# A change to a kernel

A Trainium2 kernel in raw Bass. Each change is traced through the code before it is run; then its result is given, and at the end why.

## The inputs

From the reference program:

~~~python
D_MODEL = 1024
BATCH = 1
SEQ = 256
DEPTH = 1
HEAD_DIM = 64
FOX_HEADS = 8
MOBA_HEADS = 8
FOX_WIDTH = FOX_HEADS * HEAD_DIM
MOBA_WIDTH = MOBA_HEADS * HEAD_DIM
MIX_WIDTH = FOX_WIDTH + MOBA_WIDTH
IN_WIDTH = 4 * FOX_WIDTH + FOX_HEADS + 4 * MOBA_WIDTH
FOX_Q_BLOCK = 128
MOBA_BLOCK = 256
MOBA_TOPK = 3
MOBA_Q_CHUNK = 16
RMS_EPS = 1e-6
kernel_name = "hybrid_fox_moba_block"
_drawn_inputs = setup_inputs
def setup_inputs(seed: int = 0) -> dict:
    key = jax.random.key(seed)
    kx, k1, k2, k3, k4, k5 = jax.random.split(key, 6)
    x = jax.random.normal(kx, (BATCH, SEQ, D_MODEL), jnp.float32)
    norm_pre_g = 1.0 + 0.02 * jax.random.normal(k1, (DEPTH, D_MODEL), jnp.float32)
    w_in = jax.random.normal(k2, (DEPTH, D_MODEL, IN_WIDTH), jnp.float32) * D_MODEL ** -0.5
    fox_forget_b = jax.random.uniform(k3, (DEPTH, FOX_HEADS), jnp.float32, minval=1.0, maxval=5.0)
    w_out = jax.random.normal(k4, (DEPTH, MIX_WIDTH, D_MODEL), jnp.float32) * MIX_WIDTH ** -0.5
    norm_post_g = 1.0 + 0.02 * jax.random.normal(k5, (DEPTH, D_MODEL), jnp.float32)
    return {"x": x, "norm_pre_g": norm_pre_g, "w_in": w_in, "fox_forget_b": fox_forget_b,
            "w_out": w_out, "norm_post_g": norm_post_g}
def setup_inputs(seed=0):
    import zlib
    import numpy as np
    out = dict(_drawn_inputs(seed))
    spreads = {}
    factors = {}
    for name, (base, spread) in spreads.items():
        noise = np.random.default_rng([zlib.crc32(name.encode()), seed]).standard_normal(out[name].shape)
        drawn = base * np.exp(spread * noise) if base else spread * noise
        out[name] = __import__('jax').numpy.asarray(drawn.astype(out[name].dtype))
    for name, factor in factors.items():
        out[name] = (out[name] * factor).astype(out[name].dtype)
    return out
~~~

## The kernel

This version passes the check below. Parts that the changes do not touch are left out, as marked.

~~~python
from contextlib import ExitStack
import concourse.bass as bass
from concourse import mybir
F32 = mybir.dt.float32
F32R = mybir.dt.float32r
ALU = mybir.AluOpType
ACT = mybir.ActivationFunctionType
P = 128
SEQ = 256
D_MODEL = 1024
HEAD_DIM = 64
HEADS = 8
KT = D_MODEL // P
TT = SEQ // P
PAIRS = 2 * HEADS // 2
# ... lines 16 to 22 stand in the diff
RING = 4
OUT_OWN = 4
EPS = 1e-6
# ... lines 26 to 54 stand in the diff
        v_pair = sb("v_pair", [P, 2, 2 * TT, P], F32R)
        q_hi = sb("q_hi", [P, 2, SEQ], F32R)
        q_lo = sb("q_lo", [P, 2, SEQ], F32R)
        k_wide = [sb(f"k_wide_{n}", [P, 2, SEQ], F32R) for n in PARTS]
        bias = sb("bias", [P, 2, NB])
        logits = sb("logits", [P, 2, NB])
        probs = sb("probs", [P, 2, NB])
        p_t0 = [sb(f"p_t0_{n}", [P, 2, SEQ], F32R) for n in PARTS]
        p_t1 = [sb(f"p_t1_{n}", [P, 2, P], F32R) for n in PARTS]
        gate = sb("gate", [P, PAIRS, SEQ])
        y32 = sb("y32", [P, SEQ])
        ident = sb("ident", [P, P])
# ... lines 67 to 69 left out
        slope_col = sb("slope_col", [P, HEADS])
        rrow = sb("rrow", [P, SEQ])
        row_ssq = sb("row_ssq", [P, TT])
        ms = sb("ms", [P, TT])
        root = sb("root", [P, TT])
        rstd = sb("rstd", [P, TT])
        newton = sb("newton", [P, 2, TT])
        neg_max = sb("neg_max", [P, 4])
        row_sum = sb("row_sum", [P, 4])
        row_inv = sb("row_inv", [P, 4])
        out_sq = sb("out_sq", [P, 5])
# ... lines 81 to 97 stand in the diff
        pt1_ps = bank[5][:, 0:2 * P].rearrange("p (a n) -> p a n", a=2)
        pv_ps = bank[6][:, :].rearrange("p (a n) -> p a n", a=2)
        out_groups = [(0, slice(0, HALF), bank[7][:, :]), (0, slice(HALF, D_MODEL), bank[0][:, :]),
# ... lines 101 to 126 stand in the diff
        s_gmul, s_gate = sem("gate_products"), sem("gates_ready")
        s_qhi, s_qlo = sem("q_hi"), sem("q_lo")
        s_khi, s_klo = sem("k_hi"), sem("k_lo")
        s_qk = sem("scores_ready")
        s_bias = sem("bias_ready")
        s_logits = sem("logits_ready")
        s_exp = sem("exp_done")
# ... lines 134 to 137 left out
        s_y, s_yhi, s_ylo = sem("y_ready"), sem("y_hi"), sem("y_lo")
        s_group = sem("out_group")
        s_osq, s_oms, s_oroot = sem("out_squares"), sem("out_mean_square"), sem("out_root")
        s_ypost, s_yscaled = sem("y_post_ready"), sem("y_post_scaled")
        s_fin = [[sem(f"fin_ready{t}{c}") for c in range(2)] for t in range(TT)]
        s_stored = sem("stored")
# ... lines 144 to 167 stand in the diff
                if u % 2 and 0 <= j < OUT_OWN:
                    if j > 1:
                        sp.wait_ge(s_olo, j - 1)
                    sp.dma_start(raw_out[:, j % 2, :], w_out[j]).then_inc(s_raw_out_in[j % 2], 16)
# ... lines 172 to 178 stand in the diff
                sp.dma_start(v_pair[:, (i - 1) % 2, :, :].bitcast(F32),
                             v[:, :, (i - 1) * P:i * P].bitcast(F32)).then_inc(s_vpair_in[(i - 1) % 2], 16)
                for u in range(QK_0 + 6 + 2 * i, QK_0 + 8 + 2 * i):
                    if u < UNITS:
# ... lines 183 to 189 stand in the diff
                sp.wait_ge(s_fin[t][c], 1)
                sp.dma_start(out[t, :, c * HALF:(c + 1) * HALF],
                             x_nat[:, t, c * HALF:(c + 1) * HALF]).then_inc(s_stored, 16)
            sp.wait_ge(s_stored, 16 * 2 * TT)
        @block.gpsimd
        def _(pool):
            done = [0]
            def link(ins):
                done[0] += 1
                ins.then_inc(s_pool, 1)
                pool.wait_ge(s_pool, done[0])
            pool.memset(ones[:, :], 1.0).then_inc(s_ones, 1)
            link(pool.memset(ident[:, :], 0.0))
            pool.affine_select(out=ident[:, :], in_=ident[:, :], compare_op=ALU.not_equal, fill=1.0,
                               base=0, pattern=[[-1, P]], channel_multiplier=1).then_inc(s_const, 1)
            for part in k_wide:
                pool.memset(part[:, :, :].bitcast(F32), 0.0).then_inc(s_const, 1)
            pool.memset(ones_row, 1.0).then_inc(s_const, 1)
# ... lines 208 to 210 left out
            pool.iota(dist[:, P:NB], pattern=[[1, SEQ]], base=-P, channel_multiplier=-1,
                      allow_small_or_imprecise_dtypes=True).then_inc(s_pool, 1)
            for n in range(HEADS):
                pool.memset(slope_col[:, n:n + 1], 2.0 ** (-8.0 * (n + 1) / HEADS) / SCALE).then_inc(s_pool, 1)
            done[0] += 3 + HEADS
            pool.wait_ge(s_pool, done[0])
            for m in (causal, dist):
                for lo, hi, base in ((0, P, 0), (P, NB, P)):
                    pool.affine_select(out=m[:, lo:hi], in_=m[:, lo:hi], compare_op=ALU.is_ge, fill=MASKED,
                                       base=base, pattern=[[-1, hi - lo]], channel_multiplier=1).then_inc(s_pool, 1)
                    done[0] += 1
            def fox_bias(i):
                for lo, hi in ((0, P), (P, NB)):
                    last = pool.tensor_tensor(bias[:, :, lo:hi], decay[:, bass.ds(2 * i, 2), 0:hi - lo],
                                              causal[:, lo:hi].unsqueeze(1).to_broadcast((P, 2, hi - lo)), ALU.add)
                    if lo == 0:
                        last.then_inc(s_bias, 1)
                last.then_inc(s_bias, 1)
            def moba_bias(i):
                for lo, hi in ((0, P), (P, NB)):
                    pool.tensor_tensor(bias[:, :, lo:hi],
                                       dist[:, lo:hi].unsqueeze(1).to_broadcast((P, 2, hi - lo)),
                                       slope_col[:, bass.ds(2 * i - HEADS, 2)].unsqueeze(2).to_broadcast((P, 2, hi - lo)),
                                       ALU.mult).then_inc(s_bias, 1)
            def norm_probs(i):
                pool.wait_ge(s_inv, i + 1)
                for t, (lo, hi) in enumerate(((0, P), (P, NB))):
                    pool.tensor_tensor(probs[:, :, lo:hi], probs[:, :, lo:hi],
                                       row_inv[:, t::2].unsqueeze(2).to_broadcast((P, 2, hi - lo)),
                                       ALU.mult).then_inc(s_norm, 1)
            def y_low(i):
                pool.wait_ge(s_yhi, i + 1)
                pool.tensor_tensor(y[1][:, bass.ds(i, 1), :], y32[:, :].unsqueeze(1),
                                   y[0][:, bass.ds(i, 1), :].bitcast(F32), ALU.subtract).then_inc(s_ylo, 1)
            pool.wait_ge(s_pool, done[0])
            pool.wait_ge(s_decay_in, 16)
# ... lines 247 to 263 left out
            pool.wait_ge(s_xnat_in, 16)
            pool.wait_ge(s_ypost, 2)
            pool.wait_ge(s_rstd, 2)
            pool.tensor_tensor(y_post[:, 0, HALF:], y_post[:, 0, HALF:], rstd[:, 0:1].to_broadcast((P, HALF)),
                               ALU.mult).then_inc(s_yscaled, 1)
            pool.wait_ge(s_yscaled, 1)
# ... lines 270 to 342 stand in the diff
                nc.scalar.activation(p_t0[0][:, :, :], pt0_ps, ACT.Copy).then_inc(s_pthi, 1)
                nc.scalar.activation(p_t1[0][:, :, :], pt1_ps, ACT.Copy).then_inc(s_pthi, 1)
            def exps(i):
                for a in range(2):
                    act.wait_ge(s_logits, 4 * i + 2 * a + 2)
                    for t, (lo, hi) in enumerate(((0, P), (P, NB))):
                        c = 2 * a + t
                        nc.scalar.activation(probs[:, a, lo:hi], logits[:, a, lo:hi], ACT.Exp,
                                             bias=neg_max[:, c:c + 1], scale=-1.0,
                                             accum_out=row_sum[:, c:c + 1]).then_inc(s_exp, 1)
            def y_high(i):
                act.wait_ge(s_y, 2 * i + 2)
                nc.scalar.activation(y[0][:, bass.ds(i, 1), :], y32[:, :].unsqueeze(1), ACT.Copy).then_inc(s_yhi, 1)
            def query_high(i, b):
                act.wait_ge(s_used, QK_0 + 1 + 2 * i)
                nc.scalar.activation(q_hi[:, b, :], bank[0][:, 0:SEQ], ACT.Copy).then_inc(s_qhi, 1)
            def key_high(i):
                act.wait_ge(s_used, QK_0 + 2 + 2 * i)
                for a, own in enumerate(head_rows):
                    nc.scalar.activation(k_wide[0][own, a, :], bank[1][own, 0:SEQ], ACT.Copy).then_inc(s_khi, 1)
# ... lines 363 to 365 left out
            def attend(i, b, n, first=0, fresh=False):
                unit_high((2 * b + 2) % RING, n, 2 * i + QK_0 - 1)
# ... lines 368 to 389 left out
            unit_high(2, 16 * (UNITS // RING + 1), UNITS - 1)
            y_high(PAIRS - 3)
            probs_high(PAIRS - 2)
            unit_high(3, 16 * (UNITS // RING + 1), UNITS)
# ... lines 394 to 397 left out
            nc.scalar.activation(junk[:, 0, 0:1], rstd[:, 0:1], ACT.Sqrt).then_inc(s_table, 1)
            act.wait_ge(s_table, 2)
            for n, (t, cols, group) in enumerate(out_groups):
                act.wait_ge(s_group, n + 1)
                nc.scalar.activation(junk[:, t, cols], group, ACT.Square, accum_out=out_sq[:, n:n + 1]).then_inc(s_osq, 1)
                if cols.stop == D_MODEL:
                    act.wait_ge(s_oms, t + 1)
                    nc.scalar.activation(root[:, t:t + 1], ms[:, t:t + 1], ACT.Sqrt).then_inc(s_oroot, 1)
            act.wait_ge(s_fin[TT - 1][1], 1)
            act.dma_start(out[TT - 1, :, HALF:], x_nat[:, TT - 1, HALF:]).then_inc(s_stored, 16)
        @block.vector
        def _(dve):
            done = [0]
            def link(ins):
# ... lines 412 to 441 stand in the diff
            inv, step = newton[:, 0, :], newton[:, 1, :]
            link(nc.vector.reciprocal(inv, root[:, :]))
            link(nc.vector.tensor_tensor(step, inv, inv, ALU.mult))
            link(nc.vector.tensor_tensor(step, step, ms[:, :], ALU.mult))
            link(nc.vector.tensor_scalar(step, step, -0.5, 1.5, ALU.mult, ALU.add))
            nc.vector.tensor_tensor(rstd[:, :], inv, step, ALU.mult).then_inc(s_rstd, 1)
            dve.wait_ge(s_rstd, 1)
# ... lines 449 to 481 stand in the diff
                                        ALU.subtract).then_inc(s_olo, 1)
            def gate_round(r):
                for s in range(RING):
                    unit_low((s + 2) % RING, r * RING + s + 3)
                    u = r * RING + s
# ... lines 487 to 497 stand in the diff
                        nc.vector.tensor_tensor(h[1][:, part, :], h32[:, part, :], h[0][:, part, :].bitcast(F32),
                                                ALU.subtract).then_inc(s_hlo, 1)
                    if s % 2:
                        out_unit_low(r * 2 - V_UNITS // 2 + s // 2)
            gate_round(V_UNITS // RING)
            gate_round(V_UNITS // RING + 1)
# ... lines 504 to 506 left out
            def probs_low(i, scored=None):
                for n, (dst, src) in enumerate(((p_t0, pt0_ps), (p_t1, pt1_ps))):
# ... lines 509 to 511 left out
                    nc.vector.tensor_tensor(dst[1][:, :, :], src, dst[0][:, :, :].bitcast(F32),
                                            ALU.subtract).then_inc(s_ptlo, 1)
            def row_logits(i, a):
                for t, (lo, hi, ps) in enumerate(((0, P, s0_ps), (P, NB, s1_ps))):
                    c = 2 * a + t
                    nc.vector.tensor_tensor_reduce(out=logits[:, a, lo:hi], in0=ps[:, a, :], in1=bias[:, a, lo:hi],
                                                   scale=-SCALE, scalar=3.0e38, op0=ALU.add, op1=ALU.min,
# ... lines 519 to 522 left out
            def query_low(i, b):
                dve.wait_ge(s_qhi, i + 1)
                nc.vector.tensor_tensor(q_lo[:, b, :], bank[0][:, 0:SEQ], q_hi[:, b, :].bitcast(F32),
                                        ALU.subtract).then_inc(s_qlo, 1)
            def key_low(i):
                dve.wait_ge(s_khi, 2 * i + 2)
                for a, own in enumerate(head_rows):
                    nc.vector.tensor_tensor(k_wide[1][own, a, :], bank[1][own, 0:SEQ],
                                            k_wide[0][own, a, :].bitcast(F32), ALU.subtract).then_inc(s_klo, 1)
            def gated(i):
                dve.wait_ge(s_pv, i + 1)
                for a in range(2):
                    rows = slice(a * HEAD_DIM, (a + 1) * HEAD_DIM)
                    nc.vector.tensor_tensor(y32[rows, :].unsqueeze(1), pv_ps[rows, a:a + 1, :],
                                            gate[rows, bass.ds(i, 1), :], ALU.mult).then_inc(s_y, 1)
# ... lines 538 to 581 left out
            def times_g(n):
                t, cols, group = out_groups[n]
                dve.wait_ge(s_osq, n + 1)
                nc.vector.tensor_tensor(y_post[:, t, cols], group, gpost_row[:, cols], ALU.mult).then_inc(s_ypost, 1)
            def out_rstd(t, groups):
                r, a, m = newton[:, 0, t:t + 1], newton[:, 1, t:t + 1], ms[:, t:t + 1]
                for n in groups:
                    dve.wait_ge(s_osq, n + 1)
                    if n == groups[0]:
                        ins = nc.vector.tensor_scalar(m, out_sq[:, n:n + 1], 1.0 / D_MODEL, EPS, ALU.mult, ALU.add)
                    else:
                        ins = nc.vector.scalar_tensor_tensor(out=m, in0=out_sq[:, n:n + 1], scalar=1.0 / D_MODEL,
# ... lines 594 to 596 left out
                ins.then_inc(s_oms, 1)
# ... lines 598 to 601 left out
                link(nc.vector.reciprocal(r, root[:, t:t + 1]))
                link(nc.vector.scalar_tensor_tensor(out=a, in0=r, scalar=a, in1=r, op0=ALU.mult, op1=ALU.mult))
                nc.vector.scalar_tensor_tensor(out=rstd[:, t:t + 1], in0=a, scalar=1.5, in1=r, op0=ALU.add,
                                               op1=ALU.mult).then_inc(s_rstd, 1)
                dve.wait_ge(s_rstd, t + 2)
            def residual(t, c, groups):
                dve.wait_ge(s_ypost, groups)
                cols = slice(c * HALF, (c + 1) * HALF)
                nc.vector.scalar_tensor_tensor(out=x_nat[:, t, cols], in0=y_post[:, t, cols], scalar=rstd[:, t:t + 1],
                                               in1=x_nat[:, t, cols], op0=ALU.mult, op1=ALU.add).then_inc(s_fin[t][c], 1)
# ... lines 612 to 620 left out
        def _(pe):
            def products(dst, stationary, moving, count):
                n = 0
                for j in range(count):
                    for a, b in PASSES:
                        n += 1
# ... lines 627 to 669 stand in the diff
                last = nc.tensor.matmul(rrow_ps[:, t * P:(t + 1) * P], ones[:, :], diag[:, t, :], start=True, stop=True)
            last.then_inc(s_rbc, 1)
            for u in range(6, V_UNITS):
                value_unit(u)
            def column_unit(dst, s, x_parts):
                last = products(dst[:, 0:SEQ], lambda a, j: w[a][:, s, j * P:(j + 1) * P],
                                lambda b, j: x_parts[b][:, j, :], KT)
                last.then_inc(s_used, 1)
            def gate_unit(s, u):
                pe.wait_ge(s_lo, u + 1)
                column_unit(bank[s % 2], s, xg)
            pe.wait_ge(s_rrow, 1)
            for s in range(RING):
# ... lines 683 to 688 stand in the diff
                    gate_unit(s, r * RING + s)
            def scores(i, b):
                pe.wait_ge(s_qhi, i + 1)
                pe.wait_ge(s_qlo, i + 1)
                pe.wait_ge(s_khi, 2 * i + 2)
                pe.wait_ge(s_klo, 2 * i + 2)
                for dst, rows, keys in ((s0_ps, slice(0, P), P), (s1_ps, slice(P, SEQ), SEQ)):
                    nc.tensor.matmul(dst, q_hi[:, b, rows], k_wide[0][:, :, 0:keys], start=True, stop=False)
                    nc.tensor.matmul(dst, q_hi[:, b, rows], k_wide[1][:, :, 0:keys], start=False, stop=False)
                    last = nc.tensor.matmul(dst, q_lo[:, b, rows], k_wide[0][:, :, 0:keys], start=False, stop=True)
                last.then_inc(s_qk, 1)
            def transposes(i):
                pe.wait_ge(s_norm, 2 * i + 2)
                for a in range(2):
                    nc.tensor.transpose(pt0_ps[:, a, 0:P], probs[:, a, 0:P], ident[:, :])
                    nc.tensor.transpose(pt0_ps[:, a, P:SEQ], probs[:, a, P:2 * P], ident[:, :])
                    last = nc.tensor.transpose(pt1_ps[:, a, :], probs[:, a, 2 * P:3 * P], ident[:, :])
                last.then_inc(s_pt, 1)
            def values(i, b, loads):
                pe.wait_ge(s_vpair_in[b], 16 * loads)
                pe.wait_ge(s_ptlo, 2 * i + 2)
                order = [(0, PASSES[0])] + [(1, x) for x in PASSES] + [(0, x) for x in PASSES[1:]]
                for n, (t, (x, z)) in enumerate(order):
                    dst = pv_ps if t == 0 else pv_ps[:, :, P:SEQ]
                    last = nc.tensor.matmul(dst, v_pair[:, b, x * TT + t, :], (p_t0, p_t1)[t][z][:, :, :],
                                            start=n == 0, stop=n == len(order) - 1)
                last.then_inc(s_pv, 1)
            def query(i, b):
                pe.wait_ge(s_lo, QK_0 + 1 + 2 * i)
                column_unit(bank[0], 2 * b, h)
            def key(i, b):
                pe.wait_ge(s_lo, QK_0 + 2 + 2 * i)
# ... lines 721 to 747 left out
            def out_part(g, pairs):
                t, cols, dst = out_groups[g]
                for p in pairs:
                    for a, b in PASSES:
                        wide = wo[b][:, p, cols] if p < OUT_OWN else w[b][:, p - OUT_OWN, cols]
                        last = nc.tensor.matmul(dst, y[a][:, p, t * P:(t + 1) * P], wide,
# ... lines 754 to 756 left out
            pe.wait_ge(s_olo, OUT_OWN)
            pe.wait_ge(s_ylo, OUT_OWN)
# ... lines 759 to 764 left out
            pe.wait_ge(s_lo, UNITS + 2)
# ... lines 766 to 778 left out
            pe.wait_ge(s_lo, UNITS + 4)
            pe.wait_ge(s_ylo, PAIRS)
            for g, first in enumerate((6, 6, 4, 4, 4)):
                out_part(g, range(first, PAIRS)).then_inc(s_group, 1)
def kernel(**inputs):
    import numpy as np
    import concourse.bacc as bacc
    from concourse.bass_utils import run_bass_kernel_spmd
    x = np.asarray(inputs["x"])[0]
    w_in = np.asarray(inputs["w_in"])[0]
    group = HEADS * HEAD_DIM
    names = ["qa", "ka", "va", "ga", "fa", "qb", "kb", "vb", "gb"]
    widths = [group] * 4 + [HEADS] + [group] * 4
    starts = np.cumsum([0] + widths)
# ... lines 793 to 813 stand in the diff
    arrays = {n: np.ascontiguousarray(a) for n, a in arrays.items()}
    nc = bacc.Bacc("TRN2", target_bir_lowering=False, num_devices=1)
    aps = {n: nc.dram_tensor("in_" + n, a.shape, mybir.dt.from_np(a.dtype), kind="ExternalInput").ap()
           for n, a in arrays.items()}
    aps["out"] = nc.dram_tensor("out_0", (TT, P, D_MODEL), F32, kind="ExternalOutput").ap()
    hybrid_layer(nc, **aps)
    result = run_bass_kernel_spmd(nc, [{"in_" + n: a for n, a in arrays.items()}], core_ids=[0])
    return result.results[0]["out_0"].reshape(1, SEQ, D_MODEL)
~~~

## The check

Each version is built for the chip and then run in the instruction-level simulator with its race detector on. The run must end, and the outputs must be finite and agree with the reference within bounds. A version can fail by a data race, a semaphore race, a deadlock, NaN or inf, wrong values, a read of memory that it has not written, or a refusal by the build. The simulator fills memory that was never written with NaN and refuses most reads of bytes that still belong to an earlier tile.

## Change 1, to the kernel above

~~~diff
--- before.py
+++ after.py
@@ -16,7 +16,11 @@
 FOX_PAIRS = HEADS // 2
 HALF = D_MODEL // 2
 UNIT = 1024
-V_UNITS = PAIRS * P * D_MODEL // (P * UNIT)
+V_UNITS = KT
+V_WIDTH = D_MODEL + HEADS
+V_GROUPS = 3
+GROUP = V_WIDTH // V_GROUPS
+PIECED = 2
 G_UNITS, QK_UNITS = PAIRS, 2 * PAIRS
 UNITS = V_UNITS + G_UNITS + QK_UNITS
 QK_0 = V_UNITS + G_UNITS
@@ -26,29 +30,29 @@
 SCALE = HEAD_DIM ** -0.5
 MASKED = -1e32
 PARTS = ("hi", "lo")
-X_LOADS = 4
-WARM_UP = 8
+X_LOADS = ((0, 1), (1, 2), (2, 4), (4, 6), (6, 8))
+WARM_UP = 12
 N_CONST = 4
 PASSES = ((0, 0), (0, 1), (1, 0))
+V_PASSES = ((0, 0), (1, 0), (0, 1))
 NB = P + SEQ
-def hybrid_layer(nc, xt, x, g_pre, w_units, w_f, f_bias, w_out, g_post, out):
+def hybrid_layer(nc, xt, x, w_v, w_units, f_bias, w_out, g_post, out):
     ctx = ExitStack()
     def sb(name, shape, dt=F32):
         return ctx.enter_context(nc.sbuf_tensor(name, shape, dt))
     def sem(name):
         return ctx.enter_context(nc.semaphore(name))
     with ctx:
-        x_t = sb("x_t", [P, KT, SEQ])
+        x_t = sb("x_t", [P, KT, SEQ + 1])
         xg = [sb(f"xg_{n}", [P, KT, SEQ], F32R) for n in PARTS]
         h32 = sb("h32", [P, KT, SEQ])
         h = [sb(f"h_{n}", [P, KT, SEQ], F32R) for n in PARTS]
         squares = sb("squares", [P, KT, SEQ])
-        gpre_col = sb("gpre_col", [P, KT])
         gpost_row = sb("gpost_row", [P, D_MODEL])
-        wf = sb("wf", [P, KT, HEADS])
-        fb_col = sb("fb_col", [HEADS, 1])
-        raw = sb("raw", [P, RING, UNIT])
-        w = [sb(f"w_{n}", [P, RING, UNIT], F32R) for n in PARTS]
+        fb_row = sb("fb_row", [P, HEADS])
+        forget = sb("forget", [P, 4, TT, HEADS])
+        raw = sb("raw", [P, RING, V_WIDTH])
+        w = [sb(f"w_{n}", [P, RING, V_WIDTH], F32R) for n in PARTS]
         raw_out = sb("raw_out", [P, 2, UNIT])
         wo = [sb(f"wo_{n}", [P, OUT_OWN, D_MODEL], F32R) for n in PARTS]
         v = sb("v", [P, 2 * TT, D_MODEL], F32R)
@@ -81,17 +85,16 @@
         y = xg
         diag = bias[:, 0, 0:SEQ].rearrange("p (t n) -> p t n", t=TT)
         decay = squares
-        x_nat = x_t[:, :, :].rearrange("p a b -> p (a b)").rearrange("p (t d) -> p t d", t=TT)
-        fz = logits[0:HEADS, :, :].rearrange("p a n -> p (a n)").rearrange("p (a n) -> p a n", n=SEQ)
+        x_nat = x_t[:, :, :].rearrange("p a b -> p (a b)")[:, 0:TT * D_MODEL].rearrange("p (t d) -> p t d", t=TT)
+        decay_row = logits[0:HEADS, 0, 0:SEQ]
         ones_row = probs[0:HEADS, 0, 0:SEQ]
-        f_neg = probs[0:HEADS, 1, 0:SEQ]
         junk = squares[:, :, :].rearrange("p a b -> p (a b)").rearrange("p (t d) -> p t d", t=TT)
         x_rows = h32[:, :, :].rearrange("p a b -> p (a b)").rearrange("p (t d) -> p t d", t=TT)
         y_post = x_rows
         decay_dram = nc.dram_tensor("decay_rows_scratch", (HEADS, SEQ), F32, kind="Internal").ap()
         bank = [ctx.enter_context(nc.psum_tensor(f"bank{b}", [P, HALF], F32)) for b in range(8)]
-        v_banks = [[bank[2], bank[3]], [bank[4], bank[5]]]
-        warm_ps, rrow_ps, f_ps = bank[6], bank[1], bank[7]
+        v_banks = [[bank[2 + V_GROUPS * t + c][:, 0:GROUP] for c in range(V_GROUPS)] for t in range(TT)]
+        warm_ps, rrow_ps, f_ps = bank[0], bank[1], bank[2]
         s0_ps = bank[2][:, 0:2 * P].rearrange("p (a n) -> p a n", a=2)
         s1_ps = bank[3][:, :].rearrange("p (a n) -> p a n", a=2)
         pt0_ps = bank[4][:, :].rearrange("p (a n) -> p a n", a=2)
@@ -101,26 +104,26 @@
                       (1, slice(0, HALF), bank[1][:, :]), (1, slice(HALF, HALF + SEQ), bank[2][:, 0:SEQ]),
                       (1, slice(HALF + SEQ, D_MODEL), bank[3][:, 0:SEQ])]
         head_rows = [slice(0, HEAD_DIM), slice(HEAD_DIM, P)]
-        s_g_in, s_wf_in, s_fb_in = sem("g_pre_in"), sem("w_f_in"), sem("f_bias_in")
-        s_x_in = [sem(f"x_in{c}") for c in range(X_LOADS)]
+        s_fb_in = sem("f_bias_in")
+        s_x_in = [sem(f"x_in{c}") for c in range(len(X_LOADS))]
         s_gpost_in, s_xnat_in = sem("gpost_in"), sem("x_nat_in")
         s_raw_in = [sem(f"raw_in{s}") for s in range(RING)]
-        s_raw_half = sem("unit_0_first_half_in")
+        s_piece_in = [[sem(f"unit_{u}_piece_{c}_in") for c in range(V_GROUPS - 1)] for u in range(PIECED)]
         s_raw_out_in = [sem(f"raw_out_in{s}") for s in range(2)]
         s_vpair_in = [sem(f"v_pair_in{s}") for s in range(2)]
         s_hi, s_lo = sem("unit_hi"), sem("unit_lo")
-        s_half_hi, s_half_lo = sem("unit_0_half_hi"), sem("unit_0_half_lo")
+        s_piece_hi, s_piece_lo = sem("unit_piece_hi"), sem("unit_piece_lo")
         s_used = sem("unit_used")
         s_ohi, s_olo = sem("out_unit_hi"), sem("out_unit_lo")
         s_pool, s_dve = sem("pool_chain"), sem("dve_chain")
         s_ones, s_const = sem("ones"), sem("constants")
         s_xghi, s_xglo = sem("xg_hi"), sem("xg_lo")
         s_table = sem("activation_table")
-        s_wfg, s_f = sem("wfg_ready"), sem("f_ready")
         s_xrows_in, s_ssq = sem("x_rows_in"), sem("row_squares")
         s_ms, s_root, s_rstd = sem("mean_square"), sem("root_ready"), sem("rstd_ready")
         s_diag, s_rbc, s_rrow = sem("diag_ready"), sem("rstd_broadcast"), sem("rrow_ready")
         s_fabs, s_fexp, s_fln = sem("f_abs"), sem("f_exp"), sem("f_ln")
+        s_flog, s_ftr = sem("log_forget"), sem("log_forget_transposed")
         s_decay, s_decay_st, s_decay_in = sem("decay_rows"), sem("decay_stored"), sem("decay_in")
         s_h32, s_hhi, s_hlo = sem("h32_ready"), sem("h_hi"), sem("h_lo")
         s_vhi, s_vlo = sem("v_hi"), sem("v_lo")
@@ -144,24 +147,28 @@
         block = ctx.enter_context(nc.Block())
         @block.sync
         def _(sp):
-            n = KT // X_LOADS
-            sp.dma_start(gpre_col[:, :], g_pre).then_inc(s_g_in, 16)
-            for c in range(X_LOADS):
-                sp.dma_start(x_t[:, n * c:n * c + n, :], xt[:, n * c:n * c + n, :]).then_inc(s_x_in[c], 16)
-                if c == 0:
-                    sp.dma_start(wf[:, :, :], w_f).then_inc(s_wf_in, 16)
-                    sp.dma_start(raw[:, c, 0:HALF], w_units[c, :, 0:HALF]).then_inc(s_raw_half, 16)
-                if c == 0:
-                    sp.dma_start(raw[:, c, HALF:], w_units[c, :, HALF:]).then_inc(s_raw_in[c], 16)
-                else:
-                    sp.dma_start(raw[:, c, :], w_units[c]).then_inc(s_raw_in[c], 16)
-            sp.dma_start(x_rows, x).then_inc(s_xrows_in, 16)
-            sp.dma_start(fb_col[:, :], f_bias).then_inc(s_fb_in, 16)
+            def load_x(c):
+                lo, hi = X_LOADS[c]
+                sp.dma_start(x_t[:, lo:hi, :], xt[:, lo:hi, :]).then_inc(s_x_in[c], 16)
+            for u in range(PIECED):
+                load_x(u)
+                for c in range(V_GROUPS):
+                    part = slice(c * GROUP, (c + 1) * GROUP)
+                    landed = s_piece_in[u][c] if c < V_GROUPS - 1 else s_raw_in[u]
+                    sp.dma_start(raw[:, u, part], w_v[u, :, part]).then_inc(landed, 16)
+            for u in range(PIECED, RING):
+                load_x(u)
+                sp.dma_start(raw[:, u, :], w_v[u]).then_inc(s_raw_in[u], 16)
+            load_x(RING)
             def load_unit(r, s):
                 sp.wait_ge(s_lo, r * RING + s + 1 - RING)
-                sp.dma_start(raw[:, s, :], w_units[r * RING + s]).then_inc(s_raw_in[s], 16)
-            for s in range(RING):
-                load_unit(1, s)
+                sp.dma_start(raw[:, s, 0:UNIT], w_units[r * RING + s - V_UNITS]).then_inc(s_raw_in[s], 16)
+            for u in range(RING, V_UNITS):
+                sp.wait_ge(s_lo, u + 1 - RING)
+                sp.dma_start(raw[:, u % RING, :], w_v[u]).then_inc(s_raw_in[u % RING], 16)
+                if u == RING:
+                    sp.dma_start(x_rows, x).then_inc(s_xrows_in, 16)
+                    sp.dma_start(fb_row[:, :], f_bias[0:1, :].to_broadcast((P, HEADS))).then_inc(s_fb_in, 16)
             for u in range(V_UNITS, QK_0 + RING):
                 load_unit(u // RING, u % RING)
                 j = (u - V_UNITS - 3) // 2
@@ -172,7 +179,7 @@
             sp.dma_start(gpost_row[:, :], g_post[0:1, :].to_broadcast((P, D_MODEL))).then_inc(s_gpost_in, 16)
             for s in range(RING):
                 load_unit(QK_0 // RING + 1, s)
-            sp.wait_ge(s_vlo, 2 * TT)
+            sp.wait_ge(s_vlo, V_GROUPS * TT)
             for i in range(1, PAIRS + 1):
                 if i > 2:
                     sp.wait_ge(s_pv, i - 2)
@@ -183,7 +190,7 @@
                         load_unit(u // RING, u % RING)
                     elif u < UNITS + RING:
                         sp.wait_ge(s_lo, u + 1 - RING)
-                        sp.dma_start(raw[:, u % RING, :], w_out[OUT_OWN + u - UNITS]).then_inc(s_raw_in[u % RING], 16)
+                        sp.dma_start(raw[:, u % RING, 0:UNIT], w_out[OUT_OWN + u - UNITS]).then_inc(s_raw_in[u % RING], 16)
             sp.wait_ge(s_h32, KT)
             sp.dma_start(x_nat, x).then_inc(s_xnat_in, 16)
             for t, c in ((0, 0), (0, 1), (1, 0)):
@@ -270,73 +277,78 @@
             pool.tensor_tensor(x_nat[:, 0, HALF:], x_nat[:, 0, HALF:], y_post[:, 0, HALF:], ALU.add).then_inc(s_fin[0][1], 1)
         @block.scalar
         def _(act):
-            def unit_high(s, n, used=None):
+            def unit_high(s, n, used=None, width=UNIT):
                 act.wait_ge(s_raw_in[s], n)
                 if used is not None:
                     act.wait_ge(s_used, used)
-                nc.scalar.activation(w[0][:, s, :], raw[:, s, :], ACT.Copy).then_inc(s_hi, 1)
+                nc.scalar.activation(w[0][:, s, 0:width], raw[:, s, 0:width], ACT.Copy).then_inc(s_hi, 1)
             def out_unit_high(j):
                 act.wait_ge(s_raw_out_in[j % 2], 16 * (j // 2 + 1))
                 nc.scalar.activation(wo[0][:, j, :], raw_out[:, j % 2, :], ACT.Copy).then_inc(s_ohi, 1)
             act.wait_ge(s_ones, 1)
             nc.scalar.activation(root[:, 0:1], ones[:, 0:1], ACT.Sqrt).then_inc(s_table, 1)
-            act.wait_ge(s_g_in, 16)
-            n = KT // X_LOADS
             def row_squares(t):
                 nc.scalar.activation(junk[:, t, :], x_rows[:, t, :], ACT.Square,
                                      accum_out=row_ssq[:, t:t + 1]).then_inc(s_ssq, 1)
-            for c in range(X_LOADS):
+            def x_high(j):
+                nc.scalar.activation(xg[0][:, j, :], x_t[:, j, 0:SEQ], ACT.Copy,
+                                     scale=x_t[:, j, SEQ:SEQ + 1]).then_inc(s_xghi, 1)
+            for c, (lo, hi) in enumerate(X_LOADS):
                 act.wait_ge(s_x_in[c], 16)
-                for j in range(n * c, n * c + n):
-                    nc.scalar.activation(xg[0][:, j, :], x_t[:, j, :], ACT.Copy,
-                                         scale=gpre_col[:, j:j + 1]).then_inc(s_xghi, 1)
-                if c == 0:
-                    act.wait_ge(s_raw_half, 16)
-                    nc.scalar.activation(w[0][:, 0, 0:HALF], raw[:, 0, 0:HALF], ACT.Copy).then_inc(s_half_hi, 1)
-                    act.wait_ge(s_raw_in[0], 16)
-                    nc.scalar.activation(w[0][:, 0, HALF:], raw[:, 0, HALF:], ACT.Copy).then_inc(s_hi, 1)
-                else:
-                    unit_high(c, 16)
+                for j in range(lo, hi):
+                    x_high(j)
+                if c < PIECED:
+                    for g in range(V_GROUPS):
+                        part = slice(g * GROUP, (g + 1) * GROUP)
+                        act.wait_ge(s_piece_in[c][g] if g < V_GROUPS - 1 else s_raw_in[c], 16)
+                        nc.scalar.activation(w[0][:, c, part], raw[:, c, part],
+                                             ACT.Copy).then_inc(s_piece_hi if g < V_GROUPS - 1 else s_hi, 1)
+                elif c < RING:
+                    unit_high(c, 16, width=V_WIDTH)
+            unit_high(0, 32, 1, V_WIDTH)
             act.wait_ge(s_xrows_in, 16)
             row_squares(0)
-            unit_high(0, 32, 1)
             row_squares(1)
-            unit_high(1, 32, 2)
+            unit_high(1, 32, 2, V_WIDTH)
             act.wait_ge(s_ms, 1)
             act.wait_ge(s_table, 1)
             nc.scalar.activation(root[:, :], ms[:, :], ACT.Sqrt).then_inc(s_root, 1)
-            unit_high(2, 32, 3)
+            unit_high(2, 32, 3, V_WIDTH)
             act.preload_act_table_set("natural_log_exp_and_others")
-            def value_high(c):
-                act.wait_ge(s_used, 4 * c + 4)
-                act.wait_ge(s_rstd, 1)
-                for t in range(TT):
-                    nc.scalar.activation(v[:, t, c * HALF:(c + 1) * HALF], v_banks[c][t][:, :], ACT.Copy,
-                                         scale=rstd[:, t:t + 1]).then_inc(s_vhi, 1)
-            unit_high(3, 32, 4)
-            value_high(0)
+            unit_high(3, 32, 4, V_WIDTH)
             unit_high(0, 48, 5)
+            unit_high(1, 48, 6)
+            def value_high(t, c):
+                hi = min((c + 1) * GROUP, D_MODEL)
+                nc.scalar.activation(v[:, t, c * GROUP:hi], v_banks[t][c][:, 0:hi - c * GROUP], ACT.Copy,
+                                     scale=rstd[:, t:t + 1]).then_inc(s_vhi, 1)
+            act.wait_ge(s_used, V_UNITS)
+            act.wait_ge(s_rstd, 1)
+            value_high(0, 0)
+            value_high(0, 1)
             act.wait_ge(s_fabs, 1)
-            nc.scalar.activation(fz[:, 1, :], fz[:, 1, :], ACT.Exp, scale=-1.0).then_inc(s_fexp, 1)
+            nc.scalar.activation(forget[:, 1, :, :], forget[:, 1, :, :], ACT.Exp, scale=-1.0).then_inc(s_fexp, 1)
             act.wait_ge(s_fexp, 1)
-            nc.scalar.activation(fz[:, 2, :], fz[:, 1, :], ACT.Ln, bias=1.0).then_inc(s_fln, 1)
-            unit_high(1, 48, 6)
-            value_high(1)
+            nc.scalar.activation(forget[:, 2, :, :], forget[:, 1, :, :], ACT.Ln, bias=1.0).then_inc(s_fln, 1)
             def gate_round(r):
                 for s in range(RING):
                     unit_high((s + 2) % RING, 16 * (r + 1 + (s + 2) // RING), r * RING + s - 1)
-                    if r == V_UNITS // RING and s == 0:
+                    if r == V_UNITS // RING and s < 2:
+                        value_high(s, 2)
+                        value_high(1, s)
+                    if r == V_UNITS // RING and s >= 2:
+                        part = slice((s - 2) * KT // 2, (s - 1) * KT // 2)
+                        act.wait_ge(s_h32, (s - 1) * KT // 2)
+                        nc.scalar.activation(h[0][:, part, :], h32[:, part, :], ACT.Copy).then_inc(s_hhi, 1)
+                    if r > V_UNITS // RING and s == 0:
                         act.wait_ge(s_decay, 1)
-                        act.dma_start(decay_dram, fz[:, 0, :]).then_inc(s_decay_st, 16)
-                    if r > V_UNITS // RING and s % 2 == 0:
-                        part = slice(s // 2 * KT // 2, (s // 2 + 1) * KT // 2)
-                        act.wait_ge(s_h32, (s // 2 + 1) * KT // 2)
-                        nc.scalar.activation(h[0][:, part, :], h32[:, part, :], ACT.Copy).then_inc(s_hhi, 1)
+                        act.dma_start(decay_dram, decay_row).then_inc(s_decay_st, 16)
+                    if r > V_UNITS // RING and s == 2:
+                        act.wait_ge(s_decay_st, 16)
+                        act.dma_start(decay[:, :, :], decay_dram.partition_broadcast(P)).then_inc(s_decay_in, 16)
                     if s % 2:
                         out_unit_high(r * 2 - V_UNITS // 2 + s // 2)
             gate_round(V_UNITS // RING)
-            act.wait_ge(s_decay_st, 16)
-            act.dma_start(decay[:, :, :], decay_dram.partition_broadcast(P)).then_inc(s_decay_in, 16)
             gate_round(V_UNITS // RING + 1)
             def probs_high(i):
                 act.wait_ge(s_pt, i + 1)
@@ -412,30 +424,29 @@
                 done[0] += 1
                 ins.then_inc(s_dve, 1)
                 dve.wait_ge(s_dve, done[0])
-            def unit_low(s, count):
+            def unit_low(s, count, width=UNIT):
                 dve.wait_ge(s_hi, count)
-                nc.vector.tensor_tensor(w[1][:, s, :], raw[:, s, :], w[0][:, s, :].bitcast(F32),
+                nc.vector.tensor_tensor(w[1][:, s, 0:width], raw[:, s, 0:width], w[0][:, s, 0:width].bitcast(F32),
                                         ALU.subtract).then_inc(s_lo, 1)
-            dve.wait_ge(s_g_in, 16)
-            dve.wait_ge(s_wf_in, 16)
-            nc.vector.tensor_tensor(wf[:, :, :], wf[:, :, :],
-                                    gpre_col[:, :].unsqueeze(2).to_broadcast((P, KT, HEADS)), ALU.mult).then_inc(s_wfg, 1)
-            for j in range(KT):
-                if j == KT // X_LOADS:
-                    dve.wait_ge(s_half_hi, 1)
-                    nc.vector.tensor_tensor(w[1][:, 0, 0:HALF], raw[:, 0, 0:HALF], w[0][:, 0, 0:HALF].bitcast(F32),
-                                            ALU.subtract).then_inc(s_half_lo, 1)
-                    dve.wait_ge(s_hi, 1)
-                    nc.vector.tensor_tensor(w[1][:, 0, HALF:], raw[:, 0, HALF:], w[0][:, 0, HALF:].bitcast(F32),
-                                            ALU.subtract).then_inc(s_lo, 1)
-                elif j and j % (KT // X_LOADS) == 0:
-                    unit_low(j // (KT // X_LOADS) - 1, j // (KT // X_LOADS))
+            def x_low(j):
                 dve.wait_ge(s_xghi, j + 1)
-                nc.vector.scalar_tensor_tensor(out=xg[1][:, j, :], in0=x_t[:, j, :], scalar=gpre_col[:, j:j + 1],
-                                               in1=xg[0][:, j, :].bitcast(F32), op0=ALU.mult,
-                                               op1=ALU.subtract).then_inc(s_xglo, 1)
-            for u in range(X_LOADS - 1, 6):
-                unit_low(u % RING, u + 1)
+                nc.vector.scalar_tensor_tensor(out=xg[1][:, j, :], in0=x_t[:, j, 0:SEQ],
+                                               scalar=x_t[:, j, SEQ:SEQ + 1], in1=xg[0][:, j, :].bitcast(F32),
+                                               op0=ALU.mult, op1=ALU.subtract).then_inc(s_xglo, 1)
+            for c, (lo, hi) in enumerate(X_LOADS):
+                for j in range(lo, hi):
+                    x_low(j)
+                if c < PIECED:
+                    for g in range(V_GROUPS):
+                        part = slice(g * GROUP, (g + 1) * GROUP)
+                        last = g == V_GROUPS - 1
+                        dve.wait_ge(s_hi if last else s_piece_hi, c + 1 if last else (V_GROUPS - 1) * c + g + 1)
+                        nc.vector.tensor_tensor(w[1][:, c, part], raw[:, c, part], w[0][:, c, part].bitcast(F32),
+                                                ALU.subtract).then_inc(s_lo if last else s_piece_lo, 1)
+                elif c < RING:
+                    unit_low(c, c + 1, V_WIDTH)
+            unit_low(0, 5, V_WIDTH)
+            unit_low(1, 6, V_WIDTH)
             dve.wait_ge(s_ssq, TT)
             nc.vector.tensor_scalar(ms[:, :], row_ssq[:, :], 1.0 / D_MODEL, EPS, ALU.mult, ALU.add).then_inc(s_ms, 1)
             dve.wait_ge(s_root, 1)
@@ -449,33 +460,42 @@
             dve.wait_ge(s_const, N_CONST)
             for t in range(TT):
                 nc.vector.tensor_scalar(diag[:, t, :], ident[:, :], rstd[:, t:t + 1], None, ALU.mult).then_inc(s_diag, 1)
-            unit_low(2, 7)
-            unit_low(3, 8)
-            def value_low(c):
-                for t in range(TT):
-                    dve.wait_ge(s_vhi, 2 * c + t + 1)
-                    cols = slice(c * HALF, (c + 1) * HALF)
-                    nc.vector.scalar_tensor_tensor(out=v[:, TT + t, cols], in0=v_banks[c][t][:, :],
-                                                   scalar=rstd[:, t:t + 1], in1=v[:, t, cols].bitcast(F32),
-                                                   op0=ALU.mult, op1=ALU.subtract).then_inc(s_vlo, 1)
+            unit_low(2, 7, V_WIDTH)
             dve.wait_ge(s_rbc, 1)
             nc.vector.tensor_copy(rrow[:, :], rrow_ps[:, 0:SEQ]).then_inc(s_rrow, 1)
+            unit_low(3, 8, V_WIDTH)
             dve.wait_ge(s_rrow, 1)
-            dve.wait_ge(s_f, 1)
+            def normed(j):
+                nc.vector.scalar_tensor_tensor(out=h32[:, j, :], in0=x_t[:, j, 0:SEQ], scalar=x_t[:, j, SEQ:SEQ + 1],
+                                               in1=rrow[:, :], op0=ALU.mult, op1=ALU.mult).then_inc(s_h32, 1)
+            for j in range(KT // 2):
+                normed(j)
+            unit_low(0, 9)
+            for j in range(KT // 2, KT):
+                normed(j)
+            unit_low(1, 10)
+            def value_low(n, t, c):
+                dve.wait_ge(s_vhi, n)
+                hi = min((c + 1) * GROUP, D_MODEL)
+                nc.vector.scalar_tensor_tensor(out=v[:, TT + t, c * GROUP:hi], in0=v_banks[t][c][:, 0:hi - c * GROUP],
+                                               scalar=rstd[:, t:t + 1], in1=v[:, t, c * GROUP:hi].bitcast(F32),
+                                               op0=ALU.mult, op1=ALU.subtract).then_inc(s_vlo, 1)
+            z, size, soft, neg = (forget[:, n, :, :] for n in range(4))
+            dve.wait_ge(s_used, V_UNITS)
             dve.wait_ge(s_fb_in, 16)
-            link(nc.vector.tensor_tensor(fz[:, 0, :], f_ps[0:HEADS, 0:SEQ], rrow[0:HEADS, :], ALU.mult))
-            link(nc.vector.tensor_scalar(fz[:, 0, :], fz[:, 0, :], fb_col[:, :], None, ALU.add))
-            link(nc.vector.tensor_scalar(fz[:, 1, :], fz[:, 0, :], -1.0, None, ALU.mult))
-            nc.vector.tensor_tensor(fz[:, 1, :], fz[:, 1, :], fz[:, 0, :], ALU.max).then_inc(s_fabs, 1)
-            link(nc.vector.tensor_scalar(f_neg, fz[:, 0, :], 0.0, 1.0 / SCALE, ALU.min, ALU.mult))
-            unit_low(0, 9)
-            value_low(0)
-            unit_low(1, 10)
+            for t in range(TT):
+                last = nc.vector.scalar_tensor_tensor(out=z[:, t, :], in0=v_banks[t][V_GROUPS - 1][:, GROUP - HEADS:GROUP],
+                                                      scalar=rstd[:, t:t + 1], in1=fb_row[:, :],
+                                                      op0=ALU.mult, op1=ALU.add)
+            link(last)
+            link(nc.vector.tensor_scalar(size, z, -1.0, None, ALU.mult))
+            nc.vector.tensor_tensor(size, size, z, ALU.max).then_inc(s_fabs, 1)
+            nc.vector.tensor_scalar(neg, z, 0.0, 1.0 / SCALE, ALU.min, ALU.mult)
+            value_low(1, 0, 0)
+            value_low(2, 0, 1)
             dve.wait_ge(s_fln, 1)
-            link(nc.vector.scalar_tensor_tensor(out=fz[:, 1, :], in0=fz[:, 2, :], scalar=1.0 / SCALE, in1=f_neg,
-                                                op0=ALU.mult, op1=ALU.subtract))
-            nc.vector.tensor_tensor_scan(fz[:, 0, :], ones_row, fz[:, 1, :], 0.0, ALU.mult, ALU.add).then_inc(s_decay, 1)
-            value_low(1)
+            nc.vector.scalar_tensor_tensor(out=soft, in0=soft, scalar=1.0 / SCALE, in1=neg,
+                                           op0=ALU.mult, op1=ALU.subtract).then_inc(s_flog, 1)
             def out_unit_low(j):
                 dve.wait_ge(s_ohi, j + 1)
                 nc.vector.tensor_tensor(wo[1][:, j, :], raw_out[:, j % 2, :], wo[0][:, j, :].bitcast(F32),
@@ -487,11 +507,13 @@
                     dve.wait_ge(s_used, u + 1)
                     nc.vector.tensor_tensor(gate[:, u - V_UNITS, :], bank[s % 2][:, 0:SEQ], rrow[:, :],
                                             ALU.mult).then_inc(s_gmul, 1)
-                    if r == V_UNITS // RING:
-                        for j in (2 * s, 2 * s + 1):
-                            nc.vector.scalar_tensor_tensor(out=h32[:, j, :], in0=x_t[:, j, :],
-                                                           scalar=gpre_col[:, j:j + 1], in1=rrow[:, :],
-                                                           op0=ALU.mult, op1=ALU.mult).then_inc(s_h32, 1)
+                    if r == V_UNITS // RING and s < 2:
+                        value_low(2 * s + 3, s, 2)
+                        value_low(2 * s + 4, 1, s)
+                    if r > V_UNITS // RING and s == 0:
+                        dve.wait_ge(s_ftr, 1)
+                        nc.vector.tensor_tensor_scan(decay_row, ones_row, f_ps[0:HEADS, 0:SEQ], 0.0,
+                                                     ALU.mult, ALU.add).then_inc(s_decay, 1)
                     if r > V_UNITS // RING and s % 2 == 0:
                         dve.wait_ge(s_hhi, s // 2 + 1)
                         part = slice(s // 2 * KT // 2, (s // 2 + 1) * KT // 2)
@@ -627,43 +649,44 @@
                         last = nc.tensor.matmul(dst, stationary(a, j), moving(b, j), start=n == 1,
                                                 stop=n == count * len(PASSES))
                 return last
-            def value_half(u, n):
-                c, m = divmod(u, V_UNITS // 2)
-                j = 2 * m + n
-                if u == 0 and n == 0:
-                    pe.wait_ge(s_half_lo, 1)
-                else:
-                    pe.wait_ge(s_lo, u + 1)
-                if c == 0:
-                    pe.wait_ge(s_xglo, j + 1)
-                for a, b in PASSES:
-                    for t in range(TT):
-                        last = nc.tensor.matmul(v_banks[c][t][:, :], xg[a][:, j, t * P:(t + 1) * P],
-                                                w[b][:, u % RING, n * HALF:(n + 1) * HALF],
-                                                start=j == 0 and (a, b) == PASSES[0],
-                                                stop=j == KT - 1 and (a, b) == PASSES[-1])
+            def value_part(u, n, c):
+                a, b = V_PASSES[n]
+                for t in range(TT):
+                    last = nc.tensor.matmul(v_banks[t][c], xg[a][:, u, t * P:(t + 1) * P],
+                                            w[b][:, u % RING, c * GROUP:(c + 1) * GROUP],
+                                            start=u == 0 and n == 0, stop=u == KT - 1 and n == len(PASSES) - 1)
                 return last
+            def pieced_unit(u):
+                pe.wait_ge(s_xghi, u + 1)
+                for c in range(V_GROUPS):
+                    last = c == V_GROUPS - 1
+                    done = u + 1 if last else (V_GROUPS - 1) * u + c + 1
+                    pe.wait_ge(s_hi if last else s_piece_hi, done)
+                    value_part(u, 0, c)
+                    if c == 0:
+                        pe.wait_ge(s_xglo, u + 1)
+                    value_part(u, 1, c)
+                    pe.wait_ge(s_lo if last else s_piece_lo, done)
+                    ins = value_part(u, 2, c)
+                ins.then_inc(s_used, 1)
             def value_unit(u):
-                value_half(u, 0)
-                value_half(u, 1).then_inc(s_used, 1)
-            def forget(c):
-                pe.wait_ge(s_x_in[c], 16)
-                for j in range(c * KT // X_LOADS, (c + 1) * KT // X_LOADS):
-                    last = nc.tensor.matmul(f_ps[0:HEADS, 0:SEQ], wf[:, j, :], x_t[:, j, :], start=j == 0, stop=j == KT - 1)
-                return last
+                pe.wait_ge(s_xghi, u + 1)
+                pe.wait_ge(s_hi, u + 1)
+                for c in range(V_GROUPS):
+                    value_part(u, 0, c)
+                pe.wait_ge(s_xglo, u + 1)
+                for c in range(V_GROUPS):
+                    value_part(u, 1, c)
+                pe.wait_ge(s_lo, u + 1)
+                for c in range(V_GROUPS):
+                    ins = value_part(u, 2, c)
+                ins.then_inc(s_used, 1)
             pe.wait_ge(s_ones, 1)
             for n in range(WARM_UP):
                 nc.tensor.matmul(warm_ps[:, 0:P], ones[:, :], ones[:, :], start=True, stop=True)
-            pe.wait_ge(s_wfg, 1)
-            forget(0)
-            value_half(0, 0)
-            forget(1)
-            value_half(0, 1).then_inc(s_used, 1)
-            value_unit(1)
-            forget(2)
-            value_unit(2)
-            forget(3).then_inc(s_f, 1)
-            for u in range(3, 6):
+            for u in range(PIECED):
+                pieced_unit(u)
+            for u in range(PIECED, 6):
                 value_unit(u)
             pe.wait_ge(s_diag, TT)
             for t in range(TT):
@@ -683,6 +706,11 @@
                 if s >= 2:
                     pe.wait_ge(s_gmul, s - 1)
                 gate_unit(s, V_UNITS + s)
+            pe.wait_ge(s_flog, 1)
+            pe.wait_ge(s_vlo, 1)
+            for t in range(TT):
+                last = nc.tensor.transpose(f_ps[0:HEADS, t * P:(t + 1) * P], forget[:, 2, t, :], ident[:, :])
+            last.then_inc(s_ftr, 1)
             with pe.Fori(V_UNITS // RING + 1, QK_0 // RING) as r:
                 for s in range(RING):
                     pe.wait_ge(s_gmul, r * RING + s - V_UNITS - 1)
@@ -793,21 +821,19 @@
     cols = {n: w_in[:, s:s + width] for n, s, width in zip(names, starts, widths)}
     def tiles(m):
         return m.reshape(KT, P, m.shape[1]).transpose(1, 0, 2)
-    units = [tiles(m)[:, 2 * n:2 * n + 2].reshape(P, UNIT) for m in (cols["va"], cols["vb"]) for n in range(KT // 2)]
     def pair_unit(kind, p):
         m = cols[kind + ("a" if p < FOX_PAIRS else "b")]
         c = (p % FOX_PAIRS) * P
         return tiles(m[:, c:c + P]).reshape(P, UNIT)
-    units += [pair_unit("g", p) for p in range(PAIRS)]
+    units = [pair_unit("g", p) for p in range(PAIRS)]
     for p in range(PAIRS):
         units += [pair_unit("q", p), pair_unit("k", p)]
     arrays = {
-        "xt": tiles(x.T),
+        "xt": tiles(np.concatenate([x.T, np.asarray(inputs["norm_pre_g"])[0][:, None]], axis=1)),
         "x": x.reshape(TT, P, D_MODEL).transpose(1, 0, 2),
-        "g_pre": np.asarray(inputs["norm_pre_g"])[0].reshape(KT, P).T,
+        "w_v": np.concatenate([cols["va"], cols["vb"], cols["fa"]], axis=1).reshape(KT, P, V_WIDTH),
         "w_units": np.stack(units),
-        "w_f": tiles(cols["fa"]),
-        "f_bias": np.asarray(inputs["fox_forget_b"])[0].reshape(HEADS, 1),
+        "f_bias": np.asarray(inputs["fox_forget_b"])[0].reshape(1, HEADS),
         "w_out": np.asarray(inputs["w_out"])[0].reshape(PAIRS, P, D_MODEL),
         "g_post": np.asarray(inputs["norm_post_g"])[0].reshape(1, D_MODEL),
     }
~~~

### Trace

1. The diff in order.
 - Constants: V_WIDTH = 1032, V_GROUPS = 3, GROUP = 344, PIECED = 2, five X_LOADS and V_PASSES.
 - Buffers: `x_t` gains a gain column; `raw` and `w` widen to 1032; `forget` and `fb_row` are new; `gpre_col`, `wf` and `fb_col` go.
 - Banks: values use 2 to 7, `warm_ps` 0, `rrow_ps` 1, `f_ps` 2.
 - Semaphores: piece, `s_flog` and `s_ftr` are new; `s_g_in`, `s_wfg` and `s_f` go.
 - SP: pieced loads, `w_v` loads, `s_vlo` target 6.
 - ACT: pieces, six `value_high` calls, moved `h[0]` and decay DMAs.
 - DVE: pieces, `normed`, forget arithmetic on tokens, six `value_low` calls, scan from PSUM.
 - PE: part products, two forget transposes. Host: matching arrays.

2. Shapes. `xt` is (1024, 257) tiled to (128, 8, 257), matching `x_t`. `w_v` is 512 + 512 + 8 = 1032 columns, and 3 × 344 = 1032. One bank takes 344 of its 512 fp32. Group 2 starts at 688, its value part is 336 wide, and columns 336 to 343 are the forget logits, as `GROUP - HEADS:GROUP` says. `w_units` holds 24 entries; index u − 8 runs 0 to 23.

3. SBUF bytes per partition. x_t 8224, xg 16384, h32 8192, h 16384, squares 8192, gpost 4096, fb/forget 288, raw 16512, w 33024, raw_out 8192, wo 32768, v 16384, v_pair 4096, q 4096, k_wide 4096, bias/logits/probs 9216, p_t 6144, gate 8192, y32 1024, ident 512: 206016. `slope_col`, `rrow` and the small statistics add about 1200 to 1350. Lines 67 to 69 are left out; their users suggest `ones` 512, `causal` 1536 and `dist` 1536. The total is near 210900 of about 212992, so no printed line overflows; growth is about 420 bytes.

4. Piece counters. ACT adds two `s_piece_hi` and one `s_hi` per pieced unit. For u=0 the waits are 1, 2 and `s_hi` 1; for u=1 they are 3, 4 and `s_hi` 2. DVE and PE use the same numbers. Each early piece DMA has its own semaphore. PE waits for `s_xglo` before the first xg-low pass and for the low piece before pass 2.

5. Ring. Unit 4 loads at `s_lo` 1, its high copy needs raw 32 and `s_used` 1. Unit 7 uses slot 3, 32 and 4; unit 8 uses 48 and 5; unit 9 uses 48 and 6. Then round 2, s=0 is slot 2, 48, `s_used` 7, and DVE expects `s_hi` 11. PE produces exactly 8 `s_used` increments for values. Does the RMS step block? Both row squares and high units 4 and 5 precede ACT's `s_ms` wait, so DVE can reach `s_ssq`; units 6 and 7 on PE follow the broadcast, whose inputs need only units 0 to 5. No cycle.

6. Values. `value_high` runs (0,0), (0,1), (0,2), (1,0), (1,2), (1,1); `value_low` waits 1 to 6 in that order, so `s_vlo` ends at 6. Is a bank read by two engines at once? DVE reads forget columns from banks 4 and 7 while ACT reads 2 and 3; ACT comes to bank 4 only after `s_fabs`, which follows the reads. Each low reads a bank whose high has finished. Closed.

7. Transposes into bank 2. `pe.wait_ge(s_vlo, 1)` covers bank 2's last value read, `s_flog` covers the source, and `ident` is covered through `s_diag`. Output [8, 128] twice gives 256 columns. DVE waits `s_ftr` before the scan, whose inputs are one SBUF and one PSUM operand. `ones_row` was covered by `s_const`.

8. Round 3. ACT waits `s_decay` after issuing high unit 15 by count; DVE's low needs that, then gate 12, then `s_ftr`. PE issued the transposes before gate 12. No cycle. Decay's overwrite of `squares` follows `s_decay`, hence `s_ssq`.

9. x_t and h32. `normed` starts after `s_rstd` and `s_rrow`, thus after the row squares read `x_rows`. The high copy waits `s_h32` 4 and 8; `x_nat` waits 8. DVE's later h low waits `s_hhi` 1 and 2. Ordered.

10. Forget chain on DVE. The two `z` writes are followed by `link(last)`; `size` is linked; the max increments `s_fabs`. ACT runs Exp on `size`, waits on its own `s_fexp`, and Ln fills `soft`.
 Next comes `nc.vector.tensor_scalar(neg, z, 0.0, 1.0 / SCALE, ALU.min, ALU.mult)`, with no increment. The old line was `link(nc.vector.tensor_scalar(f_neg, ...))`. What orders this write before `in1=neg` in the `soft` instruction? The waits between are `s_vhi` 1, `s_vhi` 2 and `s_fln` 1. The first two come from ACT after `s_used` and `s_rstd`. The third follows `s_fabs`, attached to the instruction before `neg`. None follows the completion of `neg`.

11. Can the two intervening lows stand in? They increment `s_vlo`, but DVE does not wait on it there. The Trainium skill's VectorE page says the DRAIN does not make a same-engine read after write safe; it also measured that one intervening DVE op removes the stale read. So the chip may well return right values, but that measured spacing is not a semaphore order. The printed DVE chains around it use `link`, or a wait on their own semaphore as after `rstd` and `rrow`. This 64-byte write to `forget[:, 3]` and its read lack one.

12. Weighing. The counts, banks and ring close. The unlinked `neg` write and its read are unordered by any semaphore on every schedule, and a detector that requires an observed completion reports it. The remaining doubt is whether the detector credits the two instructions between. The forecast is a data race on `forget[:, 3]`, within DVE.

Verdict before the run: it fails with a data race (chance of passing: 35 in 100).

### Result

The version failed with a data race.

~~~text
RaceCondition: Single-core race (core 0)
READ(forget) without proper synchronization with prior op WRITE(forget) which is DVE instruction #44, but this READ is only synchronized with DVE instructions through #43.
Prior Instruction I-721 : DVE TensorScalarPtr out=[dt.float32@forget_set+48:[[64, 128], [1, 16]]] in=[dt.float32@forget_set:[[64, 128], [1, 16]], 0, 8] op0=AluOpType.min reverse0=False op1=AluOpType.mult reverse1=False apply_transpose=False is_tensor_scalar_addr=False is_scalar_tensor_tensor=False is_tensor_tensor_scan=False negate_second_output=False 
Current Instruction I-727 : DVE TensorScalarPtr wait:S[f_ln]>=1 out=[dt.float32@forget_set+32:[[64, 128], [1, 16]]] in=[dt.float32@forget_set+32:[[64, 128], [1, 16]], 8, dt.float32@forget_set+48:[[64, 128], [1, 16]]] op0=AluOpType.mult reverse0=False op1=AluOpType.subtract reverse1=False apply_transpose=False is_tensor_scalar_addr=False is_scalar_tensor_tensor=True is_tensor_tensor_scan=False negate_second_output=False  update:S[log_forget]++1
~~~

## Trying a fix

Steps 10 to 12 found this fault. The message's I-721, DVE instruction #44, is the `neg` write at `forget_set+48`; I-727, which waits for `f_ln`, reads it as `in1=neg` while synchronized only through #43, the max that increments `s_fabs`. A repair must make DVE observe that write; the existing `link` does so.

~~~diff
--- before.py
+++ after.py
@@ -491,5 +491,5 @@
             link(nc.vector.tensor_scalar(size, z, -1.0, None, ALU.mult))
             nc.vector.tensor_tensor(size, size, z, ALU.max).then_inc(s_fabs, 1)
-            nc.vector.tensor_scalar(neg, z, 0.0, 1.0 / SCALE, ALU.min, ALU.mult)
+            link(nc.vector.tensor_scalar(neg, z, 0.0, 1.0 / SCALE, ALU.min, ALU.mult))
             value_low(1, 0, 0)
             value_low(2, 0, 1)
~~~

`link` attaches an `s_dve` increment to the `neg` write and waits for it before DVE goes on, so the later `soft` instruction reads completed bytes. The count follows `done`, and the wait depends only on DVE's own earlier work, so it adds no cycle. `s_fabs` is already issued and ACT can proceed. The other forget arithmetic is linked or crosses through `s_fabs` and `s_fln`. The remaining risk is a hidden second fault in lines left out. Chance of passing: 84 in 100.

The patched version passed the check.

The passing run confirms that this ordering was the only fault the check still found. The patch cures it: the added `link` makes DVE wait for its own write of `neg`. The wait stands before the two `value_low` calls, though only the later `soft` instruction needs it; the rest of the change stays. The patched version was not run on a chip.

## Why change 1 failed

The deciding rule comes from the message: a read needs synchronization with the prior write's completion, on the same engine too. The Trainium skill's VectorE page agrees that the DRAIN does not make such a read safe. Before the change, the `link` around the write of `f_neg` supplied that order with an increment of `s_dve` and a wait.

On a chip, harm is unlikely: the same page measured that one intervening DVE op removes the stale read, and here the two `value_low` operations stand between. This kernel was not run on a chip.

The trace in hindsight. The forecast was right. Step 10 decided it by listing the waits between write and read. Step 12 left open whether the checker credits the two lows between; the result settles that it does not. Step 3 leaned on guessed sizes for the left-out lines and on a total just under the limit; the patched version, built with the same buffers, shows that the space suffices.

To carry over. When a rewritten chain of VectorE instructions drops a `link` or increment, find for each later read an explicit drain after the writer or a wait that shows the writer complete, by an increment on the writer or, as with the two `z` writes, on a later VectorE compute instruction; an increment on the instruction before the writer does not cover it, nor do unrelated instructions in between satisfy this checker.
